# A change to a kernel

A Trainium2 kernel in raw Bass. Each change is traced through the code before it is run; then its result is given, and at the end why.

## The inputs

From the reference program:

~~~python
D_MODEL = 1024
BATCH = 1
SEQ = 512
DEPTH = 2
CONF_WIDTH = 512
CONF_KERNEL = 31
SC_WIDTH = 512
SC_KERNEL = 3
MLA_HEADS = 8
QK_NOPE = 64
QK_ROPE = 32
V_HEAD = 64
Q_LORA = 384
KV_LORA = 256
MLA_WIDTH = MLA_HEADS * V_HEAD
ROPE_THETA = 10000.0
Q_BLOCK = 128
N_BRANCH = 3
LN_EPS = 1e-5
RMS_EPS = 1e-6
DEEPNORM_ALPHA = (2 * DEPTH) ** 0.25
DEEPNORM_BETA = (8 * DEPTH) ** -0.25
ADA_SCALE = 0.5
IN_SIZES = (2 * CONF_WIDTH, CONF_WIDTH, 3 * SC_WIDTH, SC_WIDTH, Q_LORA, KV_LORA, QK_ROPE, MLA_WIDTH, N_BRANCH * D_MODEL)
D_IN = 2 * CONF_WIDTH + CONF_WIDTH + 3 * SC_WIDTH + SC_WIDTH + Q_LORA + KV_LORA + QK_ROPE + MLA_WIDTH + N_BRANCH * D_MODEL
CTX_LEN = 256
GRID_W = 64
N_MIXERS = 2
EXPAND = 2
D_INNER = EXPAND * D_MODEL
MLSTM_HEADS = 4
MLSTM_HEAD_DIM = D_INNER // MLSTM_HEADS
CHUNK = 64
CONV_K = 3
FOURIER_GROUPS = 8
FOURIER_GROUP_DIM = D_INNER // FOURIER_GROUPS
N_MLSTM_LAYERS = (DEPTH + 1) // 2
N_FOURIER_LAYERS = DEPTH // 2
EPS = 1e-6
H = MLSTM_HEADS
def setup_inputs(seed=0):
    out = dict(first_inputs(seed))
    for name, value in second_inputs(seed + 1).items():
        if name != "x":
            out[name + "_2"] = value
    return out
def setup_inputs(seed=0):
    import zlib
    import numpy as np
    out = dict(_drawn_inputs(seed))
    spreads = {}
    factors = {'b_ada': 8.0,
     'conv_a_w': 2.808,
     'conv_a_b': 8.0,
     'ln_a_g': 8.0,
     'ln_a_b': 8.0,
     'q_norm_g': 8.0,
     'kv_norm_g': 8.0,
     'w_uq': 8.0,
     'w_ukv': 4.372,
     'w_c_out': 4.558,
     'm_conv_b_2': 3.446,
     'm_b_i_2': 8.0}
    for name, (base, spread) in spreads.items():
        noise = np.random.default_rng([zlib.crc32(name.encode()), seed]).standard_normal(out[name].shape)
        drawn = base * np.exp(spread * noise) if base else spread * noise
        out[name] = __import__('jax').numpy.asarray(drawn.astype(out[name].dtype))
    for name, factor in factors.items():
        out[name] = (out[name] * factor).astype(out[name].dtype)
    return out
~~~

## The kernel

This version passes the check below. Parts that the changes do not touch are left out, as marked.

~~~python
from contextlib import ExitStack
import numpy as np
import concourse.bass as bass
from concourse import mybir
F32 = mybir.dt.float32
F32R = mybir.dt.float32r
I32 = mybir.dt.int32
ACT = mybir.ActivationFunctionType
ALU = mybir.AluOpType
AX = mybir.AxisListType.X
D = 1024
KT = D // 128
S = 512
# ... lines 14 to 17 left out
HEADS, NOPE, ROPE, VH = 8, 64, 32, 64
# ... lines 19 to 22 left out
SM_SCALE = (NOPE + ROPE) ** -0.5
# ... lines 24 to 41 left out
PER_LAYER = 87
# ... lines 43 to 65 left out
NVEC = _at
class Count:
    def __init__(self, known):
        self.n, self.at, self.known = 0, {}, known
# ... lines 70 to 77 left out
        self.at[label] = self.n
    def when(self, *label):
        return self.known[label] if self.known is not None else 1
def program(nc, io, known):
    ctx = ExitStack()
    with ctx:
        base = (nc.sbuf_base + 63) // 64 * 64
        names = [0]
        def at(offset, shape, dtype=F32):
            names[0] += 1
            return nc.alloc_sbuf_tensor_at(f"t{names[0]}_{offset}", list(shape), dtype, offset=base + offset)
# ... lines 89 to 93 left out
        R_T, R_Q, R_V, R_C = 138 * KB, 148 * KB, 180 * KB, 196 * KB
        T = 2 * KB
        x = at(R_H, [128, KT, S])
        uH, uL = at(R_U, [128, KT, S], F32R), at(R_U + 16 * KB, [128, KT, S], F32R)
        w_raw = [at(R_W + 4 * KB * i, [128, BLK]) for i in range(RING)]
        w_hi = [at(R_W + 4 * KB * (RING + i), [128, BLK], F32R) for i in range(RING)]
        w_lo = [at(R_W + 4 * KB * (2 * RING + i), [128, BLK], F32R) for i in range(RING)]
        ada_raw = [at(R_ADA + T * i, [128, S]) for i in range(2)]
        ada_row = at(136 * KB, [128, S])
        ada_first = [at(o * KB, [128, 2, S]) for o in (*range(92, 133, 4), *range(148, 164, 4), 144, *range(164, 196, 4))]
        q_lat, kv_lat = at(R_L, [128, 3, S]), at(R_L + 3 * T, [128, 2, S])
        qnH, qnL = at(R_L + 5 * T, [128, 3, S], F32R), at(R_L + 8 * T, [128, 3, S], F32R)
        knH, knL = at(R_L + 11 * T, [128, 2, S], F32R), at(R_L + 13 * T, [128, 2, S], F32R)
        PA = TAPS_A - 1
        a_pad, a_acc = at(R_L, [128, NA, PA + S]), at(R_L + 5 * T, [128, NA, S])
        aH, aL = at(R_L + 9 * T, [128, NA, S], F32R), at(R_L, [128, NA, S], F32R)
        sig = [at(R_H + (4 + i) * T, [128, S]) for i in range(4)] + [at(R_L + (13 + i) * T, [128, S]) for i in range(2)]
        bH, bL = at(R_B, [128, NA, S], F32R), at(R_B + 8 * KB, [128, NA, S], F32R)
        x_old = at(R_B, [128, KT, S])
        tmp = [at(R_T + T * i, [128, S]) for i in range(5)]
        b_pad = at(R_L + 9 * T, [128, TAPS_B - 1 + S])
        o_rows = at(R_L + 13 * T, [128, HEADS * VH])
        qf, kf = at(R_Q, [96, HEADS, S]), at(R_Q + 16 * KB, [96, HEADS, S])
        mH, mL = at(R_Q, [128, KT, S], F32R), at(R_Q + 16 * KB, [128, KT, S], F32R)
        v_tok = at(R_V, [128, 4, HEADS * VH])
        prob, prob_t = at(R_V + 8 * KB, [128, 2, S]), at(R_V + 12 * KB, [128, 2, S])
        cH, cL = at(R_V, [128, NA, S], F32R), at(R_V + 8 * KB, [128, NA, S], F32R)
        a_gate, o_t = at(R_H, [128, NA, S]), at(R_H + 8 * KB, [128, NA, S])
        rope = at(R_C, [128, S])
        ident, mask, ones = (at(R_C + T + 512 * i, [128, 128]) for i in range(3))
        vec = at(R_C + 2 * T, [128, NVEC])
        o_small = R_C + 2 * T + 4 * NVEC
        o_small += -o_small % 64
        c_in = at(o_small, [128, KT, 4])
        c_act = at(o_small + 128, [128, KT, 4])
        c_t = at(o_small + 256, [128, KT, 4])
        ada = at(o_small + 384, [128, 5, 3 * KT])
# ... lines 131 to 137 stand in the diff
        assert base + o_small <= nc.sbuf_usable_end, o_small
        banks = [ctx.enter_context(nc.psum_tensor(f"bank{i}", [128, 512], F32)) for i in range(8)]
        x_park = nc.dram_tensor("x_park", [KT, 128, S], F32, kind="Internal").ap()
        pe_done, act_done, dve_done = sem("pe_done"), sem("act_done"), sem("dve_done")
        weights_hi, weights_lo = sem("weights_hi"), sem("weights_lo")
        raw_landed = [sem(f"raw_landed{i}") for i in range(RING)]
        ada_landed = [sem(f"ada_landed{i}") for i in range(2)]
        ada_first_landed = [sem(f"ada_first_landed{i}") for i in range(ADA_PARTS)]
        ada_sums, ada_taken, gate_taken = sem("ada_sums"), sem("ada_taken"), sem("gate_taken")
        c_landed, consts_landed, pos_landed, x_landed = (sem(f"{n}_landed") for n in ("c", "consts", "pos", "x"))
        x_parked, x_back, out_stored = sem("x_parked"), sem("x_back"), sem("out_stored")
        cH2, cL2 = at(84 * KB, [128, KT, CTX], F32R), at(92 * KB, [128, KT, CTX], F32R)
        xcH, xcL = at(100 * KB, [128, NC, SEQ], F32R), at(112 * KB, [128, NC, SEQ], F32R)
        ctx_x = at(100 * KB, [128, KT, CTX])
        ctx_tmp = [at((108 + i) * KB, [128, CTX]) for i in range(5)]
        kH, kL = at(124 * KB, [128, NC, SEQ], F32R), at(136 * KB, [128, NC, SEQ], F32R)
        qH, qL = at(148 * KB, [128, NC, S], F32R), at(156 * KB, [128, NC, S], F32R)
        qcH, qcL = at(164 * KB, [128, CTX], F32R), at(165 * KB, [128, CTX], F32R)
        xm_f = [at((166 + 3 * i) * KB, [128, SEQ]) for i in range(2)]
        xmH, xmL = at(172 * KB, [128, SEQ], F32R), at(175 * KB, [128, SEQ], F32R)
        grid_pad = at(178 * KB, [128, GR + 2, GW + 2])
        line_pad = at(178 * KB + 2688, [128, CTX + 2])
        c_acc = [at((182 + 3 * i) * KB, [128, SEQ]) for i in range(2)]
        gate_w = at(188 * KB, [128, 3 * NC, 128], F32R)
        c_sig = at(194 * KB, [128, SEQ])
        g_in, g_z, g_e, g_lf, g_one = (at((84 + 3 * i) * KB, [128, SEQ]) for i in range(5))
        g_F = [at((99 + 3 * i) * KB, [128, SEQ]) for i in range(2)]
        g_M = [at((105 + 3 * i) * KB, [128, SEQ]) for i in range(2)]
        g_m = [at((111 + 3 * i) * KB, [128, SEQ]) for i in range(2)]
        g_Mb = at(117 * KB, [128, SEQ])
        xm_t = at(84 * KB, [128, NC, SEQ])
        y_a = at(84 * KB, [128, NC, S])
        vH, vL = at(96 * KB, [128, 6, DH], F32R), at(108 * KB, [128, 6, DH], F32R)
# ... lines 171 to 201 left out
        s_parked, xc_low = sem("s_parked"), sem("xc_low")
        xm_back, xc_back, s_back = sem("xm_back"), sem("xc_back"), sem("s_back")
        A_ORDER = [("x", 0, 0), ("gates", 0), ("x", 0, 1), ("x", 0, 2), ("x", 0, 3)]
        for h in range(MH):
            A_ORDER += [("x", h + 1, 0)] if h + 1 < MH else []
            A_ORDER += [("q", h, 0), ("q", h, 1), ("k", h, 0), ("k", h, 1)]
            A_ORDER += [("gates", h + 1)] + [("x", h + 1, c) for c in (1, 2, 3)] if h + 1 < MH else []
        AB = {key: BASE_A + i for i, key in enumerate(A_ORDER)}
        def B_Z(h): return BASE_B + PER_HEAD_B * h
        def B_W(h): return BASE_B + PER_HEAD_B * h + 8
        def B_FU(g): return BASE_F + (4 * g - 2 if g else 0)
        def B_FZ(g): return BASE_F + 4 * g + (4 if g + 1 < FG else 2)
        B_FO = BASE_F + 4 * FG
        F_BANK = (2, 3, 7)
        S_BANK = ((4, 5), (0, 2))
        V_BANK = (6, 7, 2, 3, 6, 7)
        W_BANK = (0, 1, 6, 7)
        GQ, GK, GV = 0, NC, 2 * NC
        cp, ca, cd = (Count(known and known[i]) for i in range(3))
        p, a, d = cp.mark, ca.mark, cd.mark
        P, A, Dn = cp.when, ca.when, cd.when
        def V(name, l=0, j=0, n=1):
            return vec[:, VEC[name, l] + j:VEC[name, l] + j + n]
        block = ctx.enter_context(nc.Block())
        def B_QL(l): return PER_LAYER * l
        def B_KVL(l): return PER_LAYER * l + 3
        def B_KR(l): return PER_LAYER * l + 5
        def B_UQ(l): return PER_LAYER * l + 6
        def B_UKV(l): return PER_LAYER * l + 9
        def B_A(l): return PER_LAYER * l + 11
        def B_B(l): return PER_LAYER * l + 19
        def B_AG(l): return PER_LAYER * l + 35
        def B_CG(l): return PER_LAYER * l + 39
# ... lines 235 to 241 stand in the diff
            return g * 16 + n if l == 0 else 96 + g * 8 + n // 2
        @block.sync
        def _(sp):
            sp.dma_start(c_in[:], io["c_cols"]).then_inc(c_landed, 16)
            sp.dma_start(vec[:], io["vectors"]).then_inc(consts_landed, 16)
            sp.dma_start(ident[:], io["ident"]).then_inc(consts_landed, 16)
            sp.dma_start(mask[:], io["causal"]).then_inc(consts_landed, 16)
            for k in range(1, 16, 2):
                sp.dma_start(ada_first[k][:], io["w_ada"][2 * k:2 * k + 2].rearrange("t p c -> p t c"))\
                    .then_inc(ada_first_landed[k // 4], 16)
            for r in range(RING):
                sp.dma_start(w_raw[r][:], io["blocks"][r]).then_inc(raw_landed[r], 16)
            for k in range(2):
                sp.dma_start(ada_raw[k][:], io["w_ada"][48 + k]).then_inc(ada_landed[k], 16)
            def load_block(b, slot):
                sp.wait_ge(weights_lo, b + 1)
                sp.dma_start(w_raw[slot][:], io["blocks"][b + RING]).then_inc(raw_landed[slot], 16)
            def load_two_groups(i, l, ahead=2):
                for j in range(24):
                    load_block(i * 24 + (PER_LAYER * l + j), j % RING)
                    for n in range(16):
                        k = ada_block(l, j // 12, n)
                        if ADA_STEPS[n] == j % 12 and (l == 0 or n % 2) and (ahead or k < 96 + 14):
                            sp.wait_ge(ada_sums, i * 32 + (96 * l + 16 * (j // 12) + n + 1))
                            sp.dma_start(ada_raw[k % 2][:], io["w_ada"][i * (32 if l == 0 else 16) + (48 + k + 2)])\
                                .then_inc(ada_landed[k % 2], 16)
            for l in range(L1):
                groups = ADA_PARTS // 2 - (l == L1 - 1)
                with sp.Fori(0, groups) as i:
                    load_two_groups(i, l)
                if l == L1 - 1:
                    load_two_groups(groups, l, ahead=0)
# ... lines 274 to 298 left out
        def _(act):
# ... lines 300 to 310 left out
            for k in range(0, 16, 2):
                first_ada(k)
                if k == 0:
                    act.dma_start(tmp[0][:].bitcast(I32), io["positions"].partition_broadcast(128)).then_inc(pos_landed, 16)
                    act.wait_ge(c_landed, 16)
                    act.activation(c_t[:], c_in[:], ACT.Tanh, scale=0.5).then_inc(act_done, a("c_tanh"))
# ... lines 317 to 330 left out
            def layer_out(l, j):
                act.wait_ge(dve_done, Dn(l, "x_norm", j))
                act.activation(x[:, j, :], x[:, j, :], ACT.Identity, bias=V("ln_b", l, j), scale=V("ln_g", l, j))\
# ... lines 334 to 346 left out
            def norm_std(cols, n, label, tmp=tmp, bank=3):
                act.wait_ge(pe_done, P(*label, "sq", n - 1))
                act.activation(tmp[2][:, 0:cols], banks[bank][:, 0:cols], ACT.Sqrt, bias=eps_rms[:], scale=1.0 / (128 * n))\
# ... lines 350 to 353 left out
            for l in range(L1):
# ... lines 355 to 366 left out
                def evac(dst, bank, label, step, func=ACT.Copy, **kw):
                    act.wait_ge(pe_done, P(*label))
                    act.activation(dst, bank, func, **kw).then_inc(act_done, a(*label))
                    if step is not None:
                        split_to(step + 1 + RING)
                def square(dst, src, label, j, free):
                    if free is not None:
                        act.wait_ge(pe_done, P(*free))
                    act.wait_ge(act_done, A(l, label, j))
                    act.activation(dst, src, ACT.Square).then_inc(act_done, a(l, label + "_sq", j))
                for j in range(3):
                    evac(q_lat[:, j, :], banks[(0, 1, 4)[j]][:], (l, "q_lat", j), B_QL(l) + j)
                for j in range(3):
                    square(tmp[j % 2][:], q_lat[:, j, :], "q_lat", j, (l, "q_sq", j - 2) if j >= 2 else None)
                evac(kv_lat[:, 0, :], banks[1][:], (l, "kv_lat", 0), B_KVL(l))
                act.wait_ge(pe_done, P(l, "q_sq", 2))
                act.activation(tmp[2][:], banks[2][:], ACT.Sqrt, bias=eps_rms[:], scale=1.0 / QL).then_inc(act_done, a(l, "q_std"))
                evac(kv_lat[:, 1, :], banks[0][:], (l, "kv_lat", 1), B_KVL(l) + 1)
                for j in range(2):
                    square(tmp[j % 2][:], kv_lat[:, j, :], "kv_lat", j, None)
                for j in range(3):
                    act.wait_ge(dve_done, Dn(l, "qn", j))
                    act.activation(qnH[:, j, :], q_lat[:, j, :], ACT.Copy).then_inc(act_done, a(l, "qnH", j))
                act.wait_ge(pe_done, P(l, "k_rope"))
                split_to(B_KR(l) + 1 + RING)
                act.wait_ge(pe_done, P(l, "kv_sq", 1))
                act.activation(tmp[0][:], banks[2][:], ACT.Sqrt, bias=eps_rms[:], scale=1.0 / KVL).then_inc(act_done, a(l, "kv_std"))
                for h in range(HEADS):
                    evac(qf[0:NOPE, h, :], banks[Q_BANK[h % 4]][0:NOPE, :], (l, "q", h), None)
                    if h == 2:
                        for j in range(2):
                            act.wait_ge(dve_done, Dn(l, "kn", j))
                            act.activation(knH[:, j, :], kv_lat[:, j, :], ACT.Copy).then_inc(act_done, a(l, "knH", j))
                    if h in (2, 5, 7):
                        split_to(B_UQ(l) + RING + (h + 1) * 3 // 8)
                for h in range(HEADS):
                    evac(kf[0:NOPE, h, :], banks[KV_BANK[h % 2]][0:NOPE, :], (l, "k", h), None)
# ... lines 404 to 419 stand in the diff
                    n = (i + 1) * 128
                    act.wait_ge(pe_done, P(l, "probs_t", u))
                    if u >= 2:
                        act.wait_ge(pe_done, P(l, "pv", u - 2))
                    act.activation(prob_t[:, u % 2, 0:n], banks[5][:, 0:n], ACT.Copy).then_inc(act_done, a(l, "probs_t", u))
                    unit[0] += 1
                def o_turn(i):
                    act.wait_ge(pe_done, P(l, "o_t", i))
                    if l:
                        act.wait_ge(x_parked, 16 * KT)
                    act.activation(o_t[:, :, i * 128:(i + 1) * 128], banks[5][:].rearrange("p (c q) -> p c q", c=NA),
# ... lines 431 to 439 stand in the diff
                            if unit[0] > 1 and unit[0] % HEADS == 1:
                                o_turn(unit[0] // HEADS - 1)
                            probs_unit()
                for j in range(NA):
                    def mid(j=j):
                        act.wait_ge(pe_done, P(l, "a2", j))
                        if j >= 2:
                            act.wait_ge(dve_done, Dn(l, "a", j - 2))
                        act.activation(tmp[j % 2][:], banks[0][:], ACT.Tanh, scale=0.5).then_inc(act_done, a(l, "a2", j))
                        split_to(B_A(l) + 2 * j + 1 + RING)
                    units(2 * j, mid)
                    def mid(j=j):
                        act.wait_ge(pe_done, P(l, "a1", j))
                        split_to(B_A(l) + 2 * j + 2 + RING)
                    units(2 * j + 1, mid)
                for j in range(NA):
                    for k, name in enumerate(("xb", "gc", "gb", "bg")):
                        def mid(j=j, k=k, name=name):
                            act.wait_ge(pe_done, P(l, name, j))
                            if name == "xb":
                                if j:
                                    act.wait_ge(dve_done, Dn(l, "bc", j - 1))
                                act.activation(tmp[2][:], banks[k % 2][:], ACT.Copy).then_inc(act_done, a(l, "xb", j))
                            if name == "bg":
                                if j == 0:
                                    act.wait_ge(dve_done, Dn(l, "a", NA - 1))
                                else:
                                    act.wait_ge(dve_done, Dn(l, "bsilu", j - 1))
                                act.activation(tmp[0][:], banks[k % 2][:], ACT.Tanh, scale=0.5).then_inc(act_done, a(l, "bg", j))
                            split_to(B_B(l) + 4 * j + k + 1 + RING)
                        units(8 + 4 * j + k, mid)
                    act.wait_ge(dve_done, Dn(l, "b", j))
                    act.activation(bH[:, j, :], tmp[1][:], ACT.Copy).then_inc(act_done, a(l, "bH", j))
                for j in range(NA):
                    def mid(j=j):
# ... lines 475 to 479 left out
                        act.activation(tmp[0][:], banks[j % 2][:], ACT.Tanh, scale=0.5).then_inc(act_done, a(l, "ag", j))
                        split_to(B_AG(l) + j + 1 + RING)
                    units(24 + j, mid)
                for j in range(NA):
# ... lines 484 to 488 left out
                    act.activation(tmp[0][:], banks[j % 2][:], ACT.Tanh, scale=0.5).then_inc(act_done, a(l, "cg", j))
# ... lines 490 to 495 left out
                    act.activation(cH[:, j, :], tmp[1][:], ACT.Copy, scale=0.5).then_inc(act_done, a(l, "cH", j))
                def merge_gate(j, k):
# ... lines 498 to 503 left out
                    act.activation(sig[3 * c + k][:], banks[(3 * c + k) % 2][:], ACT.Tanh, scale=0.5)\
# ... lines 505 to 515 left out
                act.activation(tmp[2][:], banks[3][:], ACT.Sqrt, bias=eps_ln[:], scale=1.0 / WA).then_inc(act_done, a(l, "a_std"))
                merge_gate(0, 1)
                for j in range(NA):
# ... lines 519 to 521 left out
                    act.activation(a_acc[:, j, :], a_acc[:, j, :], ACT.Identity, bias=V("ln_a_b", l, j), scale=V("ln_a_g", l, j))\
                        .then_inc(act_done, a(l, "a_affine", j))
                    act.wait_ge(act_done, A(l, "a_affine", j))
                    act.activation(tmp[j % 2][:], a_acc[:, j, :], ACT.Tanh, scale=0.5).then_inc(act_done, a(l, "a_tanh", j))
                merge_gate(0, 2)
                for j in range(NA):
                    act.wait_ge(dve_done, Dn(l, "a_out", j))
                    act.activation(aH[:, j, :], a_acc[:, j, :], ACT.Copy, scale=0.25).then_inc(act_done, a(l, "aH", j))
                    if j:
                        merge_gate(1, j - 1)
                for q in range(4):
# ... lines 533 to 536 left out
                    for c in range(2):
# ... lines 538 to 542 left out
                        act.activation(mH[:, j, :], sig[3 * c][:], ACT.Copy, scale=0.5).then_inc(act_done, a(l, "mH", j))
                for j in range(KT):
# ... lines 545 to 549 left out
                    act.activation(tmp[j % 2][:], banks[j % 2][:], ACT.Copy, scale=ada[:, l, 2 * KT + j:2 * KT + j + 1])\
# ... lines 551 to 579 left out
                act.activation(tmp[2][:], banks[3][:], ACT.Sqrt, bias=eps_ln[:], scale=1.0 / D).then_inc(act_done, a(l, "x_std"))
# ... lines 581 to 608 left out
            def pads(h, c):
                n, b = NC * h + c, xm_f[c % 2]
                act.wait_ge(dve_done, Dn("conv", *divmod(n - 1, NC)) if n else Dn("frames"))
# ... lines 612 to 614 left out
            def xc_tanh(h, c):
                act.wait_ge(dve_done, Dn("conv", h, c))
# ... lines 617 to 635 left out
            for h in range(MH):
# ... lines 637 to 652 left out
                for e in range(NC):
                    act.wait_ge(pe_done, P("k", h, e))
                    act.activation(kH[:, e, CTX:], banks[e % 2][:], ACT.Copy, scale=DH ** -0.5).then_inc(act_done, a("kH", h, e))
                    act.activation(kH[:, e, 0:CTX], banks[2 + e % 2][:, 0:CTX], ACT.Copy, scale=DH ** -0.5).then_inc(act_done, a("kcH", h, e))
# ... lines 657 to 685 left out
            act.activation(m_cols[:, :, 2:4, :], m_cols[:, :, 2:4, :], ACT.Exp, scale=-1.0).then_inc(act_done, a("guard"))
# ... lines 687 to 700 left out
            for h in range(MH):
# ... lines 702 to 727 left out
                def o_tanh(i):
                    act.wait_ge(pe_done, P("o", h, i))
                    act.wait_ge(dve_done, Dn("ya", *divmod(NC * h + i - 1, NC)) if h or i else Dn("m_cols"))
                    act.activation(t2[0][:], banks[0][:], ACT.Tanh, scale=0.5).then_inc(act_done, a("o", h, i))
                    split_to(B_Z(h) + 2 * i + 1 + RING)
                def z_tanh(i):
                    act.wait_ge(pe_done, P("z", h, i))
                    act.activation(t2[1][:], banks[1][:], ACT.Tanh, scale=0.5).then_inc(act_done, a("z", h, i))
# ... lines 736 to 742 left out
                def y_high(c):
# ... lines 744 to 746 left out
                    act.activation(yH[:, c, :], t2[2 + c % 2][:], ACT.Copy, scale=0.25).then_inc(act_done, a("yH", h, c))
# ... lines 748 to 803 left out
            def fz_evac(g):
# ... lines 805 to 807 left out
                act.activation(f_b[:], banks[5][:, 0:HP], ACT.Copy, scale=V("not_first")).then_inc(act_done, a("f_b", g))
                for c in range(2):
# ... lines 810 to 812 left out
                    act.activation(f_s[c][:], banks[c][:], ACT.Tanh, scale=0.5).then_inc(act_done, a("fz", g, c))
                    split_to(B_FZ(g) + c + 1 + RING)
            def fy_high(g):
                for c in range(2):
                    act.wait_ge(dve_done, Dn("fy", g, c))
                    act.activation(fyH[:, 2 * g + c, :], f_s[c][:], ACT.Copy, scale=0.5).then_inc(act_done, a("fyH", g, c))
# ... lines 819 to 837 left out
        def _(dve):
# ... lines 839 to 848 left out
            def low_of(scale, dst, src, hi, *label):
                dve.scalar_tensor_tensor(dst, src, scale, hi.bitcast(F32), ALU.mult, ALU.subtract).then_inc(dve_done, d(*label))
# ... lines 851 to 874 left out
            def products(block):
                l, at = divmod(block, PER_LAYER)
                while made[0] < 16 * ADA_PARTS * (l + 1):
                    g, n = divmod(made[0] - 16 * ADA_PARTS * l, 16)
                    if 12 * g + ADA_STEPS[n] > at:
                        break
                    k = ada_block(l, g, n)
                    which, tile = (n // 8, n % 8) if l == 0 else (n % 2, n // 2)
                    _, col, _ = ADA_PAIR[l][which]
                    acc, src, c = ada_acc[g % 2][which], ada_raw[k % 2], c_act[:, tile, col:col + 1]
                    dve.wait_ge(ada_landed[k % 2], 16 * (k // 2 + 1))
                    if tile == 0:
                        dve.wait_ge(ada_taken, 2 + max(6 * l + g - 1, 0))
                        dve.tensor_scalar(acc[:], src[:], c, None, ALU.mult).then_inc(ada_sums, 1)
                    else:
                        dve.wait_ge(ada_sums, made[0] - (l and 1))
                        dve.scalar_tensor_tensor(acc[:], src[:], c, acc[:], ALU.mult, ALU.add).then_inc(ada_sums, 1)
                    made[0] += 1
# ... lines 893 to 936 left out
            def norm_recip(cols, label, tmp=tmp):
                wa(*label, "std")
                dve.reciprocal(tmp[2][:, 0:cols], tmp[2][:, 0:cols]).then_inc(dve_done, d())
# ... lines 940 to 955 left out
            for l in range(L1):
# ... lines 957 to 975 left out
                products(B_QL(l) + 1)
                if l == 0:
                    wd()
                    first_ada_part(4)
                    products(B_QL(l) + 2)
                    first_ada_part(5)
                products(B_QL(l) + 3)
                wa(l, "q_std")
                dve.reciprocal(tmp[2][:], tmp[2][:]).then_inc(dve_done, d(l, "q_rstd"))
# ... lines 985 to 991 left out
                    cd.also("first_gate")
                for j in range(3):
                    wa(l, "qnH", j)
                    low(qnL[:, j, :], q_lat[:, j, :], qnH[:, j, :], l, "qnL", j)
                products(B_KR(l))
                def rotate(dst, bank, *label):
                    wd()
                    dve.tensor_tensor(tmp[3][64:96, :], bank[64:96, :], rope[64:96, :], ALU.mult).then_inc(dve_done, d())
                    dve.tensor_tensor(tmp[4][64:96, :], bank[96:128, :], rope[96:128, :], ALU.mult).then_inc(dve_done, d())
                    wd()
                    dve.tensor_tensor(dst, tmp[3][64:96, :], tmp[4][64:96, :], ALU.add).then_inc(dve_done, d(*label))
                wp(l, "k_rope")
                rotate(tmp[2][64:96, :], banks[1], l, "k_rope")
                for h in range(HEADS):
                    wp(l, "q", h)
                    rotate(qf[64:96, h, :], banks[Q_BANK[h % 4]], l, "q_pe", h)
                    if h == 1:
                        wa(l, "kv_std")
                        dve.reciprocal(tmp[0][:], tmp[0][:]).then_inc(dve_done, d())
                        wd()
                        for j in range(2):
                            dve.scalar_tensor_tensor(kv_lat[:, j, :], kv_lat[:, j, :], V("kv_norm_g", l, j), tmp[0][:],
                                                     ALU.mult, ALU.mult).then_inc(dve_done, d(l, "kn", j))
                    if h == 3:
                        for j in range(2):
                            wa(l, "knH", j)
                            low(knL[:, j, :], kv_lat[:, j, :], knH[:, j, :], l, "knL", j)
                    if h % 2 and h > 1:
                        products(B_UQ(l) + h // 2 - 1)
                for h in range(HEADS):
                    dve.tensor_copy(kf[64:96, h, :], tmp[2][64:96, :]).then_inc(dve_done, d(l, "k_pe", h))
                wp(l, "v", 3)
# ... lines 1024 to 1033 stand in the diff
                    dve.tensor_tensor(s[:, i * 128:(i + 1) * 128], s[:, i * 128:(i + 1) * 128], mask[:], ALU.add).then_inc(dve_done, d())
                    wd()
                    dve.tensor_reduce(mx[:, u % 2:u % 2 + 1], s[:, 0:(i + 1) * 128], AX, ALU.max).then_inc(dve_done, d())
                    wd()
                    dve.tensor_scalar(nb[:, u % 2:u % 2 + 1], mx[:, u % 2:u % 2 + 1], -SM_SCALE, None, ALU.mult)\
                        .then_inc(dve_done, d(l, "nmax", u))
                def o_unit(u):
# ... lines 1041 to 1047 stand in the diff
                    dve.tensor_scalar(o_rows[:, h * VH:(h + 1) * VH],
                                      banks[6 if u % 2 else 2][:, 0:VH], ri[:, u % 2:u % 2 + 1], None, ALU.mult)\
                        .then_inc(dve_done, d(l, "o", u))
                def conv_a(n):
                    while n and conv[0] < conv_ready[0] * TAPS_A:
                        j, k = conv[0] // TAPS_A, conv[0] % TAPS_A
                        src = a_pad[:, j, k:k + S]
                        if k == 0:
                            wd()
                            dve.tensor_scalar(a_acc[:, j, :], src, V("conv_a_w", l, j * TAPS_A), V("conv_a_b", l, j),
                                              ALU.mult, ALU.add).then_inc(dve_done, d(l, "tap", j, 0))
                        else:
                            wd(l, "tap", j, k - 1)
                            dve.scalar_tensor_tensor(a_acc[:, j, :], src, V("conv_a_w", l, j * TAPS_A + k), a_acc[:, j, :],
                                                     ALU.mult, ALU.add).then_inc(dve_done, d(l, "tap", j, k))
                        conv[0] += 1
# ... lines 1064 to 1072 stand in the diff
                            middle()
                        if n and unit[0]:
                            o_unit(unit[0] - 1)
                        if n:
                            unit[0] += 1
                for j in range(NA):
                    units(2 * j, lambda: None)
                    def mid(j=j):
                        wa(l, "a2", j)
                        wp(l, "a1", j)
                        twice_sigmoid_times(a_pad[:, j, PA:PA + S], tmp[j % 2][:], banks[1][:], l, "a", j)
                        conv_ready[0] += 1
                    units(2 * j + 1, mid)
                for j in range(NA):
                    units(8 + 4 * j, lambda: None)
                    def mid(j=j):
                        wa(l, "xb", j)
                        wp(l, "gc", j)
                        wd()
                        if j == 0:
                            dve.memset(b_pad[:, 0:TAPS_B - 1], 0.0).then_inc(dve_done, d())
                        dve.tensor_tensor(b_pad[:, TAPS_B - 1:], tmp[2][:], banks[1][:], ALU.mult).then_inc(dve_done, d(l, "bp", j))
                        wd()
                        if j == 0:
                            wp(l, "v", 3)
                        else:
                            wa(l, "bH", j - 1)
                        w = lambda k: V("conv_b_w", l, TAPS_B * j + k)
                        dve.tensor_scalar(tmp[2][:], b_pad[:, 0:S], w(0), None, ALU.mult).then_inc(dve_done, d())
                        for k in (1, 2):
                            wd()
                            dve.scalar_tensor_tensor(tmp[2][:], b_pad[:, k:k + S], w(k), tmp[2][:], ALU.mult, ALU.add).then_inc(dve_done, d())
                    units(9 + 4 * j, mid)
# ... lines 1106 to 1129 left out
                products(B_CG(l) + 1)
                conv_a(NA * TAPS_A)
                assert conv[0] == NA * TAPS_A
                for j in range(NA):
                    products(B_CG(l) + j + 1)
# ... lines 1135 to 1148 left out
                dve.reciprocal(tmp[2][:], tmp[2][:]).then_inc(dve_done, d())
# ... lines 1150 to 1152 left out
                products(B_Y(l) + 1)
# ... lines 1154 to 1158 left out
                for j in range(NA):
                    products(B_Y(l) + 2 + j)
                    wa(l, "aH", j)
                    low_of(0.25, aL[:, j, :], a_acc[:, j, :], aH[:, j, :], l, "aL", j)
                for j in range(KT):
                    c = 3 * (j % 2)
                    products(B_Y(l) + 9 * (j // 2) + (9 if j % 2 else 4))
# ... lines 1166 to 1205 left out
                dve.reciprocal(tmp[2][:], tmp[2][:]).then_inc(dve_done, d())
# ... lines 1207 to 1220 left out
            def conv(h, c, first=0, last=12):
# ... lines 1222 to 1241 left out
                if last == len(order):
                    cd.also("conv", h, c)
# ... lines 1244 to 1261 left out
            for c in range(NC):
                conv(0, c)
# ... lines 1264 to 1266 left out
            for h in range(MH):
# ... lines 1268 to 1270 left out
                for e in range(NC):
# ... lines 1272 to 1275 left out
                    if h + 1 < MH:
                        conv(h + 1, 0, 3 * e, 3 * e + 3)
# ... lines 1278 to 1284 left out
                if h + 1 < MH:
                    spread_gates(h + 1)
                    xm_parts(h + 1, 1)
                    for c in (1, 2, 3):
                        conv(h + 1, c)
# ... lines 1290 to 1337 left out
            def weigh(h, i):
# ... lines 1339 to 1354 left out
                dve.reciprocal(den[:, 0:2], den[:, 0:2]).then_inc(dve_done, d())
# ... lines 1356 to 1366 left out
            for h in range(MH):
# ... lines 1368 to 1430 left out
                dve.reciprocal(h_sd[:], h_sd[:]).then_inc(dve_done, d())
# ... lines 1432 to 1494 left out
            dve.reciprocal(f_rstd[:], f_rstd[:]).then_inc(dve_done, d())
# ... lines 1496 to 1500 left out
        def _(pe):
# ... lines 1502 to 1577 left out
            for l in range(L1):
# ... lines 1579 to 1589 left out
                if l == 0:
                    gate_columns(5)
                pe.wait_ge(act_done, A(l, "kv_lat", 0))
                u_chunk(banks[1], B_KR(l), (l, "k_rope"))
                pe.wait_ge(act_done, A(l, "q_std"))
                for j in range(2):
                    pe.wait_ge(act_done, A(l, "kv_lat_sq", j))
                    sum_rows(banks[2], tmp[j % 2][:], 2, j, (l, "kv_sq", j))
                pe.wait_ge(dve_done, Dn(l, "qnL", 2))
                for h in range(HEADS):
                    if h >= 4:
                        pe.wait_ge(act_done, A(l, "q", h - 4))
                        pe.wait_ge(dve_done, Dn(l, "q_pe", h - 4))
                    elif h < 2:
                        pe.wait_ge(dve_done, Dn(l, "k_rope"))
                        pe.wait_ge(act_done, A(l, "kv_lat", 1))
                    tiles = [(B_UQ(l) + (3 * h + k) // 8, (3 * h + k) % 8, qnH[:, k, :], qnL[:, k, :]) for k in range(3)]
                    ends = [B_UQ(l) + i for i in range(3) if 3 * h <= 8 * i + 7 < 3 * h + 3]
                    chunk(banks[Q_BANK[h % 4]][:], tiles, (l, "q", h), ends)
                pe.wait_ge(dve_done, Dn(l, "knL", 1))
                b = B_UKV(l)
                for h in range(HEADS):
                    if h == 0:
                        pe.wait_ge(dve_done, Dn(l, "k_rope"))
                    if h >= 2:
                        pe.wait_ge(act_done, A(l, "k", h - 2))
                    chunk(banks[KV_BANK[h % 2]][:], [(b + k, h, knH[:, k, :], knL[:, k, :]) for k in range(2)], (l, "k", h))
                for t in range(4):
                    pe.wait_ge(act_done, A(l, "v", t - 2) if t >= 2 else A(l, "k", 6 + t))
                    for k in range(2):
                        vh, vl = (w[(b + k) % RING][:].rearrange("p (h c) -> p h c", h=HEADS)[:, :, NOPE:] for w in (w_hi, w_lo))
                        xh, xl = knH[:, k, t * 128:(t + 1) * 128], knL[:, k, t * 128:(t + 1) * 128]
                        mm = product(banks[KV_BANK[t % 2]][:], xh, xl, vh, vl, k == 0, k == 1)
# ... lines 1623 to 1631 stand in the diff
                        pe.wait_ge(dve_done, Dn(l, "k_pe", HEADS - 1))
                    if u >= 2:
                        pe.wait_ge(act_done, A(l, "exp", u - 2))
                    pe.matmul(banks[3 + u % 2][:, 0:(i + 1) * 128], qf[:, h, i * 128:(i + 1) * 128],
                              kf[:, h, 0:(i + 1) * 128], start=True, stop=True).then_inc(pe_done, p(l, "s", u))
                def pv_unit(u):
                    i, h = UNITS[u]
                    pe.wait_ge(act_done, A(l, "probs_t", u))
                    if u >= 2:
                        pe.wait_ge(dve_done, Dn(l, "o", u - 2))
                    for t in range(i + 1):
                        mm = pe.matmul(banks[6 if u % 2 else 2][:, 0:VH], prob_t[:, u % 2, t * 128:(t + 1) * 128],
                                       v_tok[:, t, h * VH:(h + 1) * VH], start=(t == 0), stop=(t == i))
                    mm.then_inc(pe_done, p(l, "pv", u))
                def turn_unit(u):
                    i, h = UNITS[u]
                    if u:
                        pe.wait_ge(act_done, A(l, "probs_t", u - 1))
                    pe.wait_ge(act_done, A(l, "exp", u))
                    for t in range(i + 1):
                        mm = pe.transpose(banks[5][:, t * 128:(t + 1) * 128], prob[:, u % 2, t * 128:(t + 1) * 128], ident[:])
                    mm.then_inc(pe_done, p(l, "probs_t", u))
                def turn_outputs(i):
                    pe.wait_ge(dve_done, Dn(l, "o", 8 * i + 7))
                    pe.wait_ge(act_done, A(l, "probs_t", min(8 * i + 8, 31)))
                    for c in range(NA):
                        mm = pe.transpose(banks[5][:, c * 128:(c + 1) * 128], o_rows[:, c * 128:(c + 1) * 128], ident[:])
# ... lines 1659 to 1667 stand in the diff
                            u = unit[0]
                            tile_done = u > 1 and u % HEADS == 1
                            if tile_done:
                                turn_outputs(u // HEADS - 1)
                            if u:
                                pv_unit(u - 1)
                            if tile_done:
                                pe.wait_ge(act_done, A(l, "o_t", u // HEADS - 1))
                            turn_unit(u)
                            unit[0] += 1
                for j in range(NA):
                    def mid(j=j):
                        if j:
                            pe.wait_ge(act_done, A(l, "a2", j - 1))
                        else:
                            pe.wait_ge(act_done, A(l, "v", 2))
                        u_chunk(banks[0], B_A(l) + 2 * j, (l, "a2", j))
                    units(2 * j, mid)
                    def mid(j=j):
                        if j:
                            pe.wait_ge(dve_done, Dn(l, "a", j - 1))
                        u_chunk(banks[1], B_A(l) + 2 * j + 1, (l, "a1", j))
                    units(2 * j + 1, mid)
                for j in range(NA):
                    for k, name in enumerate(("xb", "gc", "gb", "bg")):
                        def mid(j=j, k=k, name=name):
                            if name == "xb":
                                if j:
                                    pe.wait_ge(dve_done, Dn(l, "bc", j - 1))
                                else:
                                    pe.wait_ge(act_done, A(l, "a2", NA - 1))
                            if name == "gc":
                                pe.wait_ge(dve_done, Dn(l, "bsilu", j - 1) if j else Dn(l, "a", NA - 1))
                            if name == "gb":
                                pe.wait_ge(act_done, A(l, "xb", j))
                            if name == "bg":
                                pe.wait_ge(dve_done, Dn(l, "bp", j))
                            u_chunk(banks[k % 2], B_B(l) + 4 * j + k, (l, name, j))
                        units(8 + 4 * j + k, mid)
                for j in range(NA):
                    def mid(j=j):
                        if j >= 2:
                            pe.wait_ge(dve_done, Dn(l, "ag", j - 2))
                        else:
                            pe.wait_ge(dve_done, Dn(l, ("bc", "bsilu")[j], NA - 1))
                        u_chunk(banks[j % 2], B_AG(l) + j, (l, "ag", j))
                    units(24 + j, mid)
                pv_unit(31)
                for j in range(NA):
                    pe.wait_ge(dve_done, Dn(l, "csilu_", j - 2) if j >= 2 else Dn(l, "ag", 2 + j))
                    u_chunk(banks[j % 2], B_CG(l) + j, (l, "cg", j))
                    if j == 0:
# ... lines 1720 to 1733 left out
                for j in range(NA):
                    pe.wait_ge(act_done, A(l, "a_sq", j))
                    if j == 0:
                        pe.wait_ge(act_done, A(l, "exp", 30))
# ... lines 1738 to 2202 left out
~~~

## The check

Each version is built for the chip and then run in the instruction-level simulator with its race detector on. The run must end, and the outputs must be finite and agree with the reference within bounds. A version can fail by a data race, a semaphore race, a deadlock, NaN or inf, wrong values, a read of memory that it has not written, or a refusal by the build. The simulator fills memory that was never written with NaN and refuses most reads of bytes that still belong to an earlier tile. The race detector takes semaphore waits and drains, with what follows from them, as order. Queue order serves between TensorE's matmuls and transposes, except in the row-tile case below; on another engine it does not order a compute instruction's write after an earlier compute instruction's read, whatever the distance. It also counts as data races, when nothing orders them, two engines on one PSUM bank and 32-partition quadrant, reads included; two matmuls from different row tiles of one tiling mode into one bank and quadrant; and two Pool instructions in which different Q7 cores both read or both write the same 16 partitions, the cores being counted from each operand's start partition. A wait on an engine's compute instruction covers its earlier compute instructions. Most reads of SBUF or PSUM bytes last written under another tensor's name are refused, padding included.

## Change 1, to the kernel above

~~~diff
--- before.py
+++ after.py
@@ -131,7 +131,8 @@
         o_small += 384 + 480 + 32
         eps_ln, eps_rms = at(o_small, [128, 1]), at(o_small + 32, [128, 1])
         scale1 = at(o_small + 64, [128, 2, KT])
-        mx, nb, rs, ri = (at(o_small + 128 + 32 * i, [128, 2]) for i in range(4))
+        mx, nb, ri = (at(o_small + 128 + 32 * i, [128, 2]) for i in range(3))
+        rs = at(o_small + 224, [128, 4])
         o_small += 256
         ada_acc = [[at(o + T * k, [128, S]) for k in range(2)] for o in (R_ADA + 2 * T, o_small)]
         o_small += 2 * T
@@ -235,7 +236,7 @@
         def B_Y(l): return PER_LAYER * l + 43
         def B_O(l): return PER_LAYER * l + 79
         UNITS = [(i, h) for i in range(4) for h in range(HEADS)]
-        def units_of(step): return 1 if step < 24 else 2 if step < 28 else 0
+        def units_of(step): return 0 if step == 0 else 1 if step < 23 else 2 if step < 28 else 0
         ADA_PAIR = [[(1, 0, 1), (3, 1, 4)], [(2, 1, 2), (2, 2, 3)]]
         ADA_STEPS = sorted([*range(12), *range(0, 12, 3)])
         def ada_block(l, g, n):
@@ -404,16 +405,19 @@
                 for t in range(4):
                     evac(v_tok[:, t, :], banks[KV_BANK[t % 2]][:], (l, "v", t), None)
                 split_to(B_UKV(l) + 2 + RING)
-                unit = [0]
+                unit, scored = [0], [0]
                 def exp_unit():
-                    u = unit[0]
+                    u = scored[0]
+                    if u == len(UNITS):
+                        return
+                    scored[0] += 1
                     i, h = UNITS[u]
                     n = (i + 1) * 128
                     act.wait_ge(dve_done, Dn(l, "nmax", u))
                     if u >= 2:
                         act.wait_ge(pe_done, P(l, "probs_t", u - 2))
                     act.activation(prob[:, u % 2, 0:n], banks[3 + u % 2][:, 0:n], ACT.Exp, bias=nb[:, u % 2:u % 2 + 1],
-                                   scale=SM_SCALE, accum_out=rs[:, u % 2:u % 2 + 1]).then_inc(act_done, a(l, "exp", u))
+                                   scale=SM_SCALE, accum_out=rs[:, u % 4:u % 4 + 1]).then_inc(act_done, a(l, "exp", u))
                 def probs_unit():
                     u = unit[0]
                     i, h = UNITS[u]
@@ -431,9 +435,12 @@
                                    ACT.Copy).then_inc(act_done, a(l, "o_t", i))
                 def units(step, middle):
                     n = units_of(step)
+                    if step == 0:
+                        middle()
+                        exp_unit()
+                        return
                     for k in range(max(n, 1)):
-                        if n:
-                            exp_unit()
+                        exp_unit()
                         if k == 0:
                             middle()
                         if n:
@@ -1024,10 +1031,13 @@
                 wd()
                 dve.memset(a_pad[:, :, 0:PA], 0.0).then_inc(dve_done, d(l, "a_zero"))
                 products(B_UKV(l) + 2)
-                unit, conv = [0], [0]
+                unit, scored, conv = [0], [0], [0]
                 conv_ready = [0]
                 def max_unit():
-                    u = unit[0]
+                    u = scored[0]
+                    if u == len(UNITS):
+                        return
+                    scored[0] += 1
                     i, h = UNITS[u]
                     s = banks[3 + u % 2]
                     wp(l, "s", u)
@@ -1041,7 +1051,7 @@
                     i, h = UNITS[u]
                     wp(l, "pv", u)
                     wa(l, "exp", u)
-                    dve.reciprocal(ri[:, u % 2:u % 2 + 1], rs[:, u % 2:u % 2 + 1]).then_inc(dve_done, d(l, "rsum", u))
+                    dve.reciprocal(ri[:, u % 2:u % 2 + 1], rs[:, u % 4:u % 4 + 1]).then_inc(dve_done, d(l, "rsum", u))
                     wd()
                     if i and h == 0:
                         wp(l, "o_t", i - 1)
@@ -1064,9 +1074,12 @@
                         n -= 1
                 def units(step, middle):
                     n = units_of(step)
+                    if step == 0:
+                        middle()
+                        max_unit()
+                        return
                     for k in range(max(n, 1)):
-                        if n:
-                            max_unit()
+                        max_unit()
                         if k == 0:
                             conv_a(CONV_RATE)
                             products(B_A(l) + step + 1)
@@ -1623,9 +1636,12 @@
                     mm.then_inc(pe_done, p(l, "v", t))
                 cp.also("block", b)
                 cp.also("block", b + 1)
-                unit = [0]
+                unit, scored = [0], [0]
                 def score_unit():
-                    u = unit[0]
+                    u = scored[0]
+                    if u == len(UNITS):
+                        return
+                    scored[0] += 1
                     i, h = UNITS[u]
                     if u == 0:
                         pe.wait_ge(act_done, A(l, "v", 3))
@@ -1659,9 +1675,12 @@
                     mm.then_inc(pe_done, p(l, "o_t", i))
                 def units(step, middle):
                     n = units_of(step)
+                    if step == 0:
+                        middle()
+                        score_unit()
+                        return
                     for k in range(max(n, 1)):
-                        if n:
-                            score_unit()
+                        score_unit()
                         if k == 0:
                             middle()
                         if n:
~~~

### Trace

1. The diff, hunk by hunk.
- Constants: `rs` goes from [128,2] to [128,4] at `o_small + 224`; `ri` moves from slot 3 to slot 2 (+192).
- `units_of`: step 0 gives 0, steps 1–22 give 1, steps 23–27 give 2.
- ACT: `exp_unit` uses its own counter `scored`, returns at 32, and accumulates into `rs[:, u % 4]`. Step 0 runs `middle()` and then exp 0; other steps call `exp_unit` on every k.
- DVE: `max_unit` uses `scored`, the reciprocal reads `rs[:, u % 4]`, and step 0 skips `conv_a` and `products`.
- PE: `score_unit` uses `scored`, and step 0 runs the middle and then score 0.
- Touched: banks 3/4, `prob`, `mx`, `nb`, `rs`, `ri`, and counts on pe/act/dve_done.

2. Space for the constants. `mx` is at +128, `nb` at +160, `ri` at +192, each 8 bytes per partition. `rs` is at +224 with 16 bytes, ending at +240. The next object starts after `o_small += 256`. No overlap and no growth.

3. Unit counts. Steps 1–22 give 22 units and steps 23–27 give 5·2 = 10, so 32 = len(UNITS). The scored counter gets 1 at step 0, then one per iteration: after the iteration with unit u it stands at u+2. In iteration u=30 it scores 31; in iteration u=31 the `u == len(UNITS)` return fires on all three engines alike. The closing `pv_unit(31)` still follows step 27 with unit 31 already turned. The count agrees.

4. Could the score run-ahead overwrite a live bank? `score_unit(v)` writes `banks[3 + v%2]` after `A(l,"exp",v-2)`, the last reader of that bank; exp v-2 itself waited for `nmax` v-2, which covers the DVE mask add and reduce. Trips: score 0 (step 0, bank 3), score 1 (step 1, bank 4, no wait needed), score 2 (step 2, after exp 0), score 31 (after exp 29). DVE max v enters the bank through `wp(l,"s",v)`, and ACT exp v through `nmax` v. At any moment max v+1 and exp v stand in different banks. For first use, score 0 waits for `"v", 3` and the last `k_pe`, which come after every q evacuation and q rotation on ACT and DVE. Score 1 follows score 0 in TensorE's queue, so it starts after those waits too.

5. `nb` and `mx` still have two columns with scoring one ahead. Max v writes `nb[:, v%2]`, last read by exp v-2. DVE waits for score v, which waited for exp v-2, so that write is ordered. `mx[:, v%2]` is read by the DVE `tensor_scalar` of max v-2; the `wd()` after the mask add stands before the reduce. That closes both.

6. `rs` is a buffer whose lifetime stretches. In iteration u, ACT issues exp u+1 while DVE later does `o_unit(u-1)`: with two columns these would share one column. With four, exp v overwrites the column of v-4. Exp v waits for `nmax` v. DVE issues max v in iteration v-1, after iteration v-2 ended with o v-3; so `nmax` v covers the reciprocal of v-4. Sample v=4: max 4 is in iteration 3, and iteration 2 did o 1, iteration 1 did o 0. Sample v=31: max 31 is in iteration 30, after o 28; the column's former user is 27. The reciprocal waits for `wa(l,"exp",u)`, so each column is also written before it is read.

7. `ri` keeps two columns and sees fewer fences at the end, since max returns early in iteration 31. o 30 writes `ri[:,0]`, last read by o 28's `tensor_scalar` in iteration 29. Iteration 30's max 31 has a `wd()` after it, so the order holds. o 31 writes `ri[:,1]`, last read by o 29; o 30's own `wd()` after its reciprocal covers that.

8. `prob` and `prob_t`. Exp v writes `prob[:, v%2]` after PE `"probs_t", v-2`, the transposes that read it. Turn v-2 is in iteration v-2, one before exp v's iteration v-1, so the wait can be met. `probs_unit` and `pv_unit` keep the old counter with their waits: probs u waits for pv u-2, and pv u waits for o u-2.

9. Deadlock, first trips.
- PE step 0: a2 chunk, score 0. ACT: tanh a2 after it, split, exp 0 after `nmax` 0. DVE: max 0 after score 0.
- PE step 1: score 1, a1 chunk, turn 0 (needs exp 0). DVE: max 1, then the middle (a2, a1). ACT: exp 1, then split, then probs 0.
- PE step 2: score 2 (exp 0), middle (needs a2 0 on ACT), pv 0 (probs 0), turn 1 (exp 1). ACT: exp 2 needs `nmax` 2 and turn 0.

Every wait points to an earlier place in the same step or in an earlier one.

10. Tile boundary u=9 (step 10). PE: score 10 (exp 8), middle, `turn_outputs(0)` waits for o 7, issued in DVE iteration 8, and for `probs_t` 8 on ACT, also iteration 8. Then pv 8, the wait for ACT o_t 0, turn 9. ACT: exp 10 needs max 10, the first DVE act of the step, and turn 8; then o_turn, then probs 9. DVE's o 8 (h=0, i=1) waits for o_t 0 on PE, issued before pv 8. No cycle. u=17 and u=25 have the same form; u=25 falls in the first iteration of a doubled step (22 units, 0–21, by step 22; step 24 holds 24 and 25, so it is the second), and there no middle stands between.

11. The skipped `products(B_A(l) + 1)` at step 0. Does SP starve? `B_UKV(l)+2` is position 11, so all of group 0 (`ADA_STEPS` ends at 11) is summed before. SP at j=12 calls `load_block` first, fetching block 12+RING, and then waits for sums of position 12. These now come in DVE step 1 by `products(B_A(l)+2)`, whose while loop takes positions 12 and 13. To get there DVE needs scores 0 and 1, PE needs block 11, and ACT's step 0 split reaches `B_A+1+RING`, that is block 11+RING, fetched at j=11. Nothing on that path waits for position 12. Step 1's split reaches block 12+RING, fetched before SP's wait. `ada_landed` for position 13 is triggered at j=12 in layer 0 and at j=11 in layer 1, which is reachable as well. `conv_a` at step 0 had nothing to do: `conv_ready` is 0.

12. Shift of outputs. Unit u now runs at step u+1 up to step 22. `o_rows` is first written after the DVE wait on `"v", 3`, which releases `knL` beneath it. `o_t` keeps its `x_parked` wait. PE's later `A(l,"exp",30)` covers bank 3's last read. The code around `cL` reusing `prob` space is left out; the last probs and pv units stay at the same end point, step 27 and `pv_unit(31)`.

13. Weighing. The schedule has the old shape with the score index moved up by one, and every two-slot buffer is guarded by a wait on v-2. The riskiest new access is exp v writing `rs[:, v % 4]`; `act.wait_ge(dve_done, Dn(l, "nmax", u))` closes it, since o v-3 already lies before that max. No value changes. The forecast is a pass, with the remaining doubt in left-out lines.

Verdict before the run: it passes the check (chance of passing: 90 in 100).

### Result

The version failed with a data race.

~~~text
PsumBankConflict: PSUM bank conflict (core 0): PE WRITE(bank0) and the earlier DVE READ(bank0) both use PSUM bank 0, partitions 64-95, and nothing orders them: the earlier instruction is DVE instruction #713 and engine PE is only synchronized with DVE instructions through #712.
Prior Instruction I-6642 : DVE TensorTensor wait:S[dve_done]>=606 out=[dt.float32@t62_147456_110_set+32768:[[512, 32], [1, 512]]] in=[dt.float32@bank0_set+32768:[[512, 32], [1, 512]], dt.float32@t77_200704_125_set+32768:[[512, 32], [1, 512]]] op=AluOpType.mult  update:S[dve_done]++1
Current Instruction I-13095 :  PE Matmult wait:S[weights_lo]>=99 out=[dt.float32@bank0_set:[[512, 128], [1, 512]]] in=[dt.float32r@t2_16384_50_set:[[4096, 128], [1, 512]], dt.float32r@t9_69632_57_set:[[1024, 128], [1, 128]]] start_tensor_calc=True stop_tensor_calc=False tile_size=(128, 128) tile_position=(0, 0) 
~~~

## Trying a fix

The message sets PE's bank0 matmul, waiting for `weights_lo` 99, against DVE #713, a read of bank0 partitions 64-95; PE is synchronized through #712. Block 98 is 87 + 11, `B_A(1)`, the `a2` chunk with j = 0. The read multiplies bank0 by `rope` into `tmp[3]`: `rotate`. `k_rope` uses bank 1, so this is a q rotation, likely h = 4, the first after `knL` 1. PE's q loop waits only up to `q_pe` 3. Formerly `score_unit`, with its `k_pe` wait, stood before this chunk; the step 0 branch puts `middle()` first, leaving only the ACT wait `"v", 2`. The chunk needs DVE's last q rotation. A wait in its own j = 0 branch keeps the new order. The bank 1 chunk still follows score 0.

~~~diff
--- before.py
+++ after.py
@@ -1701,4 +1701,5 @@
                         else:
                             pe.wait_ge(act_done, A(l, "v", 2))
+                            pe.wait_ge(dve_done, Dn(l, "q_pe", HEADS - 1))
                         u_chunk(banks[0], B_A(l) + 2 * j, (l, "a2", j))
                     units(2 * j, mid)
~~~

The wait on `q_pe` 7 covers every earlier DVE rotation, both partition groups included, in both layers. It adds no cycle: `q_pe` 7 needs only `q` 7, which PE issued before the k and v chunks. No count or space changes. What remains is a second fault hidden behind this one, in the score run-ahead or in a left-out use of bank 0; the printed waits on banks 3 and 4, `rs` and `prob` hold, so a pass is likely. Chance of passing: 88 in 100.

The patched version passed the check.

The run confirms that a wait on Vector's q rotations orders bank 0; it was not run on a chip. The patch cures the fault and keeps the change. "The chunk needs DVE's last q rotation" is too strong: only the last one reading bank 0 is needed. `Q_BANK` is left out, so head 4 stays likely, as the try says, and not proved. "`q_pe` 7 needs only `q` 7" is false: `kv_std`, `knH` and `products` waits also precede it.

## Why change 1 failed

The deciding rule is in the check and the PSUM page of the Trainium skill: two engines on one bank and quadrant need order, reads included. In the passing kernel score 0's wait for `k_pe`, `HEADS - 1`, issued after every rotation, gave it to the a2 chunk behind it in PE's queue. On a chip an overlap raises `PSUM_COLLISION`, and a late rotation would read overwritten data (not run).

The trace in hindsight. Step 9 went wrong. It wrote "PE step 0: a2 chunk, score 0" and tested that order for deadlock only, never asking who last read bank 0. Step 1's list of what is touched already leaves bank 0 out. Step 4 had even named the lost guard, that score 0's waits come "after every q evacuation and q rotation", but applied it only to banks 3 and 4.

Step 13's "every two-slot buffer is guarded" leaves out bank 0, which PE's moved `middle()` writes. Its claim that the schedule has "the old shape with the score index moved up by one" is false at step 0, where the middle now precedes the score, and so the riskiest new access was the a2 chunk's write to bank 0, not the one to `rs`. Step 10 contradicts itself on u=25: it is the second iteration of step 24, not "the first iteration of a doubled step".

The patched version passed with the moved order of step 0 kept, one wait added.

To carry over. When a block is moved ahead of another on one engine's queue, list the waits the other block made and check each PSUM bank or buffer that the moved block touches against its last users on every engine; an Activation wait here did not cover the Vector engine's later reads.
